# A change to a kernel

A Trainium2 kernel in raw Bass. Each change is traced through the code before it is run; then its result is given, and at the end why.

## The inputs

From the reference program:

~~~python
D_MODEL = 1024
BATCH = 1
SEQ = 512
DEPTH = 1
HEAD_DIM = 128
N_HEADS = D_MODEL // HEAD_DIM
GDN_HEADS = N_HEADS // 2
NSA_HEADS = N_HEADS - GDN_HEADS
GDN_WIDTH = GDN_HEADS * HEAD_DIM
NSA_WIDTH = NSA_HEADS * HEAD_DIM
GDN_CONV = 4
GDN_CHUNK = 64
CMP_BLOCK = 32
CMP_STRIDE = 16
SEL_BLOCK = 64
N_SELECT = 16
WINDOW = 512
Q_BLOCK = 128
D_FF = 2816
FFN_CONV = 3
N_GATES = 3
IN_SPLITS = (GDN_WIDTH, GDN_WIDTH, GDN_WIDTH, GDN_WIDTH, GDN_HEADS, GDN_HEADS,
             NSA_WIDTH, HEAD_DIM, HEAD_DIM, HEAD_DIM, HEAD_DIM, HEAD_DIM, HEAD_DIM,
             N_GATES * NSA_HEADS)
N_IN = 4 * GDN_WIDTH + 2 * GDN_HEADS + NSA_WIDTH + 6 * HEAD_DIM + N_GATES * NSA_HEADS
EPS = 1e-6
NEG_INF = -1e30
FORCE_BONUS = 1e4
CHUNK = 64
N_META = 16
META_PAD = (CHUNK - N_META % CHUNK) % CHUNK
RMS_EPS = 1e-6
GLA_HEADS = 4
GLA_DK = D_MODEL // 8
GLA_DV = D_MODEL // 4
GLA_GATE_RANK = 16
GLA_GATE_NORM = 16.0
GLA_QK = GLA_HEADS * GLA_DK
GLA_VW = GLA_HEADS * GLA_DV
def setup_inputs(seed=0):
    out = dict(first_inputs(seed))
    for name, value in second_inputs(seed + 1).items():
        if name != "x":
            out[name + "_2"] = value
    return out
def setup_inputs(seed=0):
    import zlib
    import numpy as np
    out = dict(_drawn_inputs(seed))
    spreads = {}
    factors = {'norm1_w': 4.274,
     'gdn_out_norm_w': 5.154,
     'nsa_q_norm_w': 8.0,
     'nsa_k_norm_cmp': 29.367,
     'nsa_k_norm_slc': 8.0,
     'nsa_k_norm_win': 8.0,
     'cmp_k_pos': 8.0,
     'cmp_v_pos': 61.259,
     'norm2_w': 3.692,
     'ffn_conv_b': 3.82,
     'gla_b_gate_2': 2.83,
     'gla_norm_w_2': 98.561,
     'ssd_d_2': 200.0,
     'ssd_norm_w_2': 182.304,
     'ln_final_w_2': 22.825,
     'ln_mix_w_2': 3.583,
     'ssd_conv_b_2': 32.753,
     'ln_ffn_w_2': 64.0}
    for name, (base, spread) in spreads.items():
        noise = np.random.default_rng([zlib.crc32(name.encode()), seed]).standard_normal(out[name].shape)
        drawn = base * np.exp(spread * noise) if base else spread * noise
        out[name] = __import__('jax').numpy.asarray(drawn.astype(out[name].dtype))
    for name, factor in factors.items():
        out[name] = (out[name] * factor).astype(out[name].dtype)
    return out
~~~

## The kernel

This version passes the check below. Parts that the changes do not touch are left out, as marked.

~~~python
import concourse.bass as bass
from concourse import mybir
from contextlib import ExitStack
F32 = mybir.dt.float32
R32 = mybir.dt.float32r
U32 = mybir.dt.uint32
B16 = mybir.dt.bfloat16
ALU = mybir.AluOpType
ACT = mybir.ActivationFunctionType
AX = mybir.AxisListType
M, A_, S_ = ALU.mult, ALU.add, ALU.subtract
NEG = -1e30
# ... lines 13 to 19 left out
    def wait_ge(self, mark, v):
        v += mark.base
        if v > self.met.get(mark.sem.name, 0):
            self.e.wait_ge(mark.sem, v)
            self.met[mark.sem.name] = v
    def then_inc(self, ins, mark):
        ins.then_inc(mark.sem, 1)
        self.sent[mark.name] = self.sent.get(mark.name, 0) + 1
        self.end = (mark, self.sent[mark.name])
    def settle(self):
        self.wait_ge(*self.end)
CHAINS = [
    [("ada_w", 2), ("w1", 24), ("at_s", 48), ("kV_mm", 3), ("ff", 68), ("qk_mm", 12), ("glo_mm", 2), ("vt_mm", 16),
     ("gk_t", 4), ("up_mm", 8), ("dt_mm", 1), ("x_mm", 48), ("gb_mm", 8), ("usk", 12), ("us", 8), ("w2", 8),
     ("wq_mm", 16), ("u_t", 128), ("v_mm", 63), ("vd", 8)],
# ... lines 35 to 46 left out
    [("cvs", 12), ("dc_a", 4), ("at_ex", 48), ("c_o", 4), ("fs", 22), ("qk_a", 4), ("vt", 16), ("ga", 16), ("pj_x",
     48), ("gbs", 8), ("mh", 8), ("stg", 96)],
    [("hid", 2), ("me_a", 2), ("g0_sc", 5), ("go_sq", 4), ("fhi", 22), ("gln", 2), ("ge", 8), ("oh", 8), ("dt_x",
     3), ("pj_z", 32)],
    [("me_sq", 1), ("u_sq", 15), ("at_pt", 48), ("go_rt", 4), ("ge_x", 4), ("cv2s", 24)],
    [("u_sr", 5), ("g1_sc", 5), ("go_hi", 4), ("gk_x", 4), ("pj_t", 16)],
    [("w1a", 10), ("g0_ex", 1), ("g2_sc", 5), ("go_c", 8), ("pj_tM", 4)],
    [("at_hi", 16), ("gsq", 8), ("pj_tB", 4)],
# ... lines 55 to 61 stand in the diff
    [("ve_end", 9), ("ijw", 3)],
    [("w1v", 2), ("blk", 2), ("u_rc", 5), ("at_mx", 48), ("state", 3), ("go_lo", 4), ("fg", 22), ("gcum", 1),
     ("gkn", 4), ("ol", 8), ("cv2", 24), ("ml", 8), ("ab", 96)],
    [("cv", 12), ("tm", 5), ("at_p", 48), ("c_vn", 3), ("flo", 22), ("ge_d", 4), ("dt_av", 1), ("xe", 32)],
    [("u_fin", 15), ("at_lo", 16), ("go_m", 4), ("rd", 16), ("gk_d", 4), ("ss", 32)],
    [("me_v", 2), ("kc", 2), ("me_h", 1), ("g0_dv", 21), ("ge_n", 4), ("pj_cb", 4)],
    [("dc_v", 3), ("g1_dv", 21), ("gk_c", 4), ("xd", 32)],
# ... lines 69 to 99 left out
def together(*gens):
    for _ in weave(*gens):
# ... lines 102 to 115 left out
def bc(ap, n):
    a = ap.unsqueeze(2)
    return a.to_broadcast([a.shape[0], a.shape[1], n])
def rep(ap, n):
    a = ap.unsqueeze(1)
    return a.to_broadcast([a.shape[0], n, a.shape[2]])
def flat(ap):
    return ap.rearrange("p a b -> p (a b)")
# ... lines 124 to 129 left out
def const_array():
# ... lines 131 to 152 left out
    for name, a in parts:
        CONST[name] = (off, a.shape[1])
        off += a.shape[1]
    return np.concatenate([a.astype(np.float32) for _, a in parts], axis=1)
# ... lines 157 to 214 left out
def _build(nc, D, ctx):
    s = Sems(nc, ctx)
    def sb(name, shape, dt=F32, c=ctx):
        return c.enter_context(nc.sbuf_tensor(name, shape, dt))
    cst = sb("cst", [128, D["consts"].shape[1]])
    C = {k: cst[:, o:o + n] for k, (o, n) in CONST.items()}
    cols = sb("cols", [128, D["cols"].shape[1]])
# ... lines 222 to 240 left out
    bank = [ctx.enter_context(nc.psum_tensor(f"bank{i}", [128, 512], F32)) for i in range(8)]
# ... lines 242 to 251 left out
    def norm_bufs(i, c):
        return ([sb(f"nt{j}_{i}", [128, 512], F32, c) for j in range(2)],
                [sb(f"nq{j}_{i}", [128, 512], F32, c) for j in range(3)],
# ... lines 255 to 260 left out
    with ExitStack() as ar:
# ... lines 262 to 282 left out
        with ExitStack() as a2:
# ... lines 284 to 287 left out
            PC = sb("PC", [32, 128], F32, a2)
# ... lines 289 to 305 left out
    with ExitStack() as ar:
        oT = sb("oT", [128, 8, 512], F32, ar)
        qk = sb("qk", [128, 8, 512], F32, ar)
        with ExitStack() as am:
# ... lines 310 to 312 left out
            G = sb("G", [128, 4, 512], F32, am)
            kdt = sb("kdt", [128, 2, 512], F32, am)
            msk = sb("msk", [128, 1024], U32, am)
            vm = sb("vm", [16, 1024], F32, am)
# ... lines 317 to 327 left out
    lt, ltm = flat(oT[:, 0:4, :]), oT[:, 4, 0:64]
    g2w = oT[0:16, 5, :]
    glo = flat(oT[:, 6:8, :])[0:16, 0:528]
# ... lines 331 to 371 left out
    dtx, al2, xsm = xd[:, 0:160], flat(sg[:, :, :])[:, 0:256], flat(dg[:, :, :])[0:16, :]
    with ExitStack() as ar:
        sb("choice_lists", [128, 7040], F32, ar)
        pqT = sb("pqT", [128, 16, 512], F32, ar)
        sall = sb("sall", [128, 4, 16, 128], F32, ar)
    IN_SALL = {0: 0, 1: 1, 2: 3, 3: 2}
    gsel = sb("gsel", [128, 2, 128], U32)
    with ExitStack() as ar:
        s_ = sb("s_", [128, 16, 128], F32, ar)
        sr = sb("sr", [128, 128], F32, ar)
        top = sb("top", [128, 16, 16], F32, ar)
        tix = sb("tix", [128, 16, 16], U32, ar)
        tops = [top, cols[:, 0:256].rearrange("p (n k) -> p n k", n=16), top, top]
        tixs = [tix, cst[:, 256:512].bitcast(U32).rearrange("p (n k) -> p n k", n=16), tix, tix]
        Ah = [sb(f"Ah{j}", [128, 4, 128], F32, ar) for j in range(2)]
        Bh = [sb(f"Bh{j}", [128, 4, 128], F32, ar) for j in range(2)]
        ub = [sb(f"ub{j}", [128, 1024], F32, ar) for j in range(2)]
        stage = [sb(f"stage{j}", [128, 128, 64], F32, ar) for j in range(2)]
        gst = [sb(f"gst{j}", [128, ND], F32, ar) for j in range(2)]
    past = CONST["notfirst"][0]
    sel = cst[:, past:past + 384].rearrange("p (c k) -> p c k", c=3)
    red8 = cst[:, past + 384:past + 400].rearrange("p (c k) -> p c k", c=2)
    dot = flat(mT[:, :, :])
    by_h8 = lambda ap: ap.rearrange("p (h k) -> p h k", h=8)
# ... lines 396 to 402 stand in the diff
    eq = flat(s_[:, 0:8, :]).bitcast(B16).rearrange("p (a n) -> p a n", a=16)
    place = cst[:, CONST["lvl0"][0]:CONST["lvl0"][0] + 1024].bitcast(B16).rearrange("p (a n) -> p a n", a=16)
    with ExitStack() as ar:
        gv = [sb(f"gv{j}", [128, 2, ND], F32, ar) for j in range(3)]
        wv = [sb(f"wv{j}", [128, 6, 2, 64], F32, ar) for j in range(3)]
        sb("past_choice", [128, 128], F32, ar)
        sb("ub_kept", [128, 2048], F32, ar)
        ph = [sb(f"ph{j}", [128, 2, ND], R32, ar) for j in range(2)]
        pl = [sb(f"pl{j}", [128, 2, ND], R32, ar) for j in range(2)]
        with ExitStack() as a2:
            ub += [sb(f"ub{j}", [128, 1024], F32, a2) for j in range(2, 6)]
        ub += [flat(s_[:, 8 * j:8 * j + 8, :]) for j in range(2)]
# ... lines 415 to 417 left out
        fin = sb("fin", [128, 8, 512], F32, ar)
# ... lines 419 to 421 left out
    SLOT = {(n, i): k for k, (n, i, _, _) in enumerate(plan)}
# ... lines 423 to 439 left out
    def high(a, q):
# ... lines 441 to 445 left out
        a.then_inc(a.e.activation(wh[q % 2][:, 0:n], ring[k % 4][:, 0:n], ACT.Copy), s("whi"))
# ... lines 447 to 471 left out
    def end_sc(a):
        a.then_inc(a.e.activation(dots[:, 0:1], C["ones"][:, 0:1], ACT.Copy), s("sc_end"))
# ... lines 474 to 478 left out
    def mm(p, out, pairs, start=True, stop=True, check=True):
        for i, (l, r) in enumerate(pairs):
            ins = p.e.matmul(out, l, r, start=start and i == 0, stop=stop and i == len(pairs) - 1,
                             skip_group_check=not check)
        return ins
    def mm3(p, out, pairs, start=True, stop=True, check=True):
        each = []
        for (ah, al), (bh, bl) in pairs:
            each += [(ah, bh), (ah, bl), (al, bh)]
        return mm(p, out, each, start, stop, check)
    def tr(p, out, in_):
        k = in_.shape[0]
# ... lines 491 to 524 left out
    def run(g):
        for _ in g:
# ... lines 527 to 532 left out
    def on_all_rows(p, out, r):
        for j in range(4):
            ins = p.e.matmul(out[:, 128 * j:128 * j + 128], r[:, j:j + 1].to_broadcast([128, 128]), ident, start=j == 0,
# ... lines 536 to 589 left out
    def norm_high(a, i, shift=None):
        nt, nq, nr = nb[i]
        for k in range(8):
            a.wait_ge(s("nq"), 8 * i + k + 1)
            if shift is None:
                ins = a.e.activation(hh[:, k, 16:528], nq[k % 3][:, :], ACT.Copy)
# ... lines 596 to 604 left out
    def norm_ve(v, i, src, wcol, shift=None, out=None):
# ... lines 606 to 615 left out
        for k in range(8):
            if out is not None:
                v.then_inc(stt(v.e, out[:, k, :], src[:, k, :], wcol[:, k:k + 1], bank[6][:, :], M, M), s("fin"))
# ... lines 619 to 630 left out
    def ada_ve(v, i, k0, k1):
# ... lines 632 to 636 left out
        for k in range(k0, k1):
# ... lines 638 to 642 left out
            v.then_inc(ins, s("ada_sum") if k == 7 else s("ve"))
        gone("ada", i, s("ada_sum"), ada_at[i])
    def ada_pe(p, i):
        p.wait_ge(s("ada_sum"), ada_at[i])
# ... lines 647 to 708 left out
    def units_pe(p, x):
# ... lines 710 to 712 left out
        for j in range(lo, hi):
            T, c = unit[j][0].shape[1], 4 * (j - lo)
# ... lines 715 to 720 left out
    def units_all(p, x):
        lo, hi = UNITS[x]
        p.wait_ge(s("u_sr"), x + 1)
        for j in range(lo, hi):
            T, c = unit[j][0].shape[1], 4 * (j - lo)
# ... lines 726 to 729 left out
            else:
                ins = p.e.matmul(bank[4 + j % 3][:, 0:T], ur[0:T, c:c + 1].to_broadcast([T, 128]), ident[0:T, 0:T],
                                 start=True, stop=True)
            p.then_inc(ins, s("u_all"))
    def units_square(a, x):
        for j in range(*UNITS[x]):
# ... lines 736 to 738 left out
            a.then_inc(a.e.activation(rs[j % 4][:, 0:src.shape[1]], src, ACT.Square), s("u_sq"))
    def units_at(x):
        lo, hi = UNITS[x]
        T = unit[lo][0].shape[1]
        return (slice(0, 128), slice(0, 4 * (hi - lo)), unit[lo][1]) if T == 512 else (slice(0, T), slice(0, 1), unit[lo][1])
    def units_root(a, x):
        r, c, _ = units_at(x)
# ... lines 746 to 755 left out
    def units_scale(v, x):
        for j in range(*UNITS[x]):
            src, _, fac = unit[j]
            v.wait_ge(s("u_all"), j + 1)
            v.then_inc(stt(v.e, src, src, fac, bank[4 + j % 3][:, 0:src.shape[1]], M, M), s("u_fin"))
# ... lines 761 to 785 left out
        v.then_inc(v.e.tensor_tensor(blk[:, 0:16, :], src[:, :, 0:31], bc(pos[:, 0:16], 31), A_), s("ve"))
# ... lines 787 to 791 left out
    def decay_pe(p):
        g16 = flat(sm["g"][:, :, :])
# ... lines 794 to 815 left out
    def decay_ve(v):
# ... lines 817 to 828 left out
        v.then_inc(v.e.tensor_copy(flat(sm["gc"][:, :, :]), bank[3][:, 0:16]), s("ve"))
        v.then_inc(v.e.tensor_copy(flat(sm["gt"][:, :, :]), bank[3][:, 16:32]), s("ve"))
# ... lines 831 to 845 left out
    def meta_high(a):
        a.wait_ge(s("me_v"), 2)
        a.then_inc(a.e.activation(hh[:, :, 0:16], q16[:, :, :], ACT.Copy), s("me_a"))
# ... lines 849 to 862 left out
    def win1_pe(p):
        for n in dense(p, "win1", 0, 24, 2, 8, hk, h_ready(0), lambda n: bank[n % 3][:, :],
# ... lines 865 to 878 left out
            for x, at in enumerate((8, 12, 17, 19, 22)):
                if n == at:
# ... lines 881 to 883 left out
                if n == at + 2:
# ... lines 885 to 901 left out
    def win1_sc(a):
# ... lines 903 to 928 left out
        for n in range(14, 24):
            a.wait_ge(s("w1"), n + 1)
            if n < 16:
                ins = a.e.activation(kk2[:, n - 14, :], bank[n % 3][:, :], ACT.Copy)
            elif n < 20:
                ins = a.e.activation(nsq[:, n - 16, :], bank[n % 3][:, :], ACT.Copy)
# ... lines 935 to 1053 left out
    def lane_pe(p, j):
        t = chunk(j)
        for _ in range(j):
            yield
        for i, what in enumerate(LANE):
# ... lines 1059 to 1064 left out
            elif what == "g":
                ins = four(p, ps, lambda h: [(sm["g"][:, j, h:h + 1].to_broadcast([128, 128]), C["upper"])])
            elif what == "beta":
                ins = four(p, ps, lambda h: [(sm["beta"][:, j, h:h + 1].to_broadcast([128, 128]), ident)])
# ... lines 1069 to 1086 left out
    def lane_sc(a, j):
        t, sc = chunk(j), s(f"g{j}_sc")
        ps = quad(bank[j][:, :])
        def by_head(out, by, last):
            for h in range(4):
                ins = a.e.activation(out[:, h, :], ps[:, h, :], ACT.Copy, scale=sm[by][:, j, h:h + 1])
            a.then_inc(ins, sc if last else s("sc"))
        for _ in range(j):
            yield
        for i, what in enumerate(LANE):
# ... lines 1097 to 1110 left out
            elif what == "X0":
                a.then_inc(a.e.activation(t["X"], ps, ACT.Copy), sc)
            elif what == "w":
                a.then_inc(a.e.activation(t["wT"][:, :, :], ps, ACT.Copy), sc)
            else:
                a.then_inc(a.e.activation(t["u"][:, :, :], ps, ACT.Copy), sc)
    def lane_ve(v, j):
        t, dv = chunk(j), s(f"g{j}_dv")
        ps = quad(bank[j][:, :])
        tt = v.e.tensor_tensor
        AT, XT, Y, X = t["AT"][:, :, :], t["XT"][:, :, :], t["Y"][:, :, :], t["X"]
        for _ in range(j):
# ... lines 1123 to 1154 left out
    CHAIN_AT = {x: n for n, x in enumerate(CHAIN) if x}
    def chain_pe(p):
        lanes_read(p)
        for at in CHAIN:
            yield
            if at is None:
                continue
            what, mt = at
# ... lines 1163 to 1178 left out
            elif what == "norm":
# ... lines 1180 to 1182 left out
                p.then_inc(column_sums(p, bank[3], flat(t["XT"][:, :, :]), True), s("go_mm"))
# ... lines 1184 to 1188 left out
    def chain_high(a, x):
# ... lines 1190 to 1195 left out
        ins = a.e.activation(wh[q % 2][:, c], ring[k % 4][:, c], ACT.Copy)
# ... lines 1197 to 1205 left out
    def chain_sc(a):
        for n in range(len(CHAIN)):
# ... lines 1208 to 1210 left out
            for mt in range(4):
                t, at = chunk(mt), CHAIN_AT["norm", mt]
                if n == CHAIN_AT["out", mt]:
                    a.wait_ge(s("co_mm"), mt + 1)
                    a.then_inc(a.e.activation(t["out"], quad(bank[2][:, :]), ACT.Copy), s("c_o"))
                    a.settle()
                    a.then_inc(a.e.activation(t["XT"][:, :, :], t["out"], ACT.Square), s("go_sq"))
                if n == at + 1:
                    a.wait_ge(s("go_rc"), mt + 1)
                    a.then_inc(a.e.activation(gor[:, mt, :], gor[:, mt, :], ACT.Sqrt), s("go_rt"))
                if n == CHAIN_AT["all", mt] + 1:
                    a.wait_ge(s("go_m"), mt + 1)
                    a.then_inc(a.e.activation(hh[:, 0:4, 16 + 128 * mt:144 + 128 * mt], t["out"], ACT.Copy), s("go_hi"))
    def chain_ve(v):
        tt = v.e.tensor_tensor
        for n, step in enumerate(CHAIN):
# ... lines 1227 to 1229 left out
            for mt in range(4):
                t, at = chunk(mt), CHAIN_AT["norm", mt]
# ... lines 1232 to 1246 left out
                if n == at:
# ... lines 1248 to 1251 left out
                    v.then_inc(v.e.reciprocal(r, r), s("go_rc"))
# ... lines 1253 to 1278 left out
    def attn_pe(p):
        for n in range(51):
# ... lines 1281 to 1305 left out
            if n >= 5 and n % 3 == 2:
# ... lines 1307 to 1314 left out
                pairs = [(vcmp[0:31, :], PC[0:31, 0:128])]
                pairs += [(tm[:, j, 128 * b:128 * b + 128], PT[b][:, 128 * j:128 * j + 128])
                          for b in range(2) for j in range(mt + 1)]
                p.then_inc(mm(p, pm[:, 128:256], pairs, check=False), s("at_pv"))
# ... lines 1319 to 1323 left out
    def attn_sc(a):
        for n in range(51):
# ... lines 1326 to 1332 left out
            if 2 <= n < 50:
# ... lines 1334 to 1338 left out
                if br == 0:
                    ins = a.e.activation(PC[0:31, 0:128], bank[6][0:31, 0:128], ACT.Copy)
                else:
                    ins = a.e.activation(PT[br - 1][:, 0:L], bank[6][:, 0:L], ACT.Copy)
                a.then_inc(ins, s("at_pt"))
            if n >= 5 and n % 3 == 2:
# ... lines 1345 to 1347 left out
                a.then_inc(a.e.activation(hh[:, 4 + h, 16 + 128 * mt:144 + 128 * mt], pm[:, 128:256], ACT.Copy), s("at_hi"))
# ... lines 1349 to 1359 left out
                v.then_inc(v.e.tensor_reduce(s4[:, 0:1], ps[:, 0:span_of(n)], AX.X, ALU.max), s("ve"))
# ... lines 1361 to 1404 left out
    def ff_read(z):
        if z < 8:
            return s("r1"), z + 1
        half, n = divmod(z - 8, 30)
        return (s("fc"), 22 * half + n + 1) if n < 22 else (s("rd"), 8 * half + n - 21)
# ... lines 1410 to 1435 left out
    def ffn_sc(a):
        arrive(a, 3)
        r1 = lambda k: (s("r1"), k + 1)
        for i in range(3):
            next_high(a, "wout1", i)
            for k in (2 * i, 2 * i + 1):
                norm_square(a, 1, x1, k, r1)
# ... lines 1443 to 1449 left out
        for half in range(2):
            for n in range(22):
                t = 22 * half + n
                if n % 2 == 0:
                    a.wait_ge(s("fc"), t + 1)
                    a.then_inc(a.e.activation(fcv[t % 6][:, :], fcv[t % 6][:, :], ACT.Silu), s("fs"))
                else:
# ... lines 1457 to 1459 left out
                    a.then_inc(a.e.activation(ffh[:, n // 2, :], fcv[t % 6][:, :], ACT.Copy), s("fhi"))
# ... lines 1461 to 1478 left out
    def ffn_ve(v):
        arrive(v, 3)
        v.wait_ge(s("x1"), 16)
        for n in range(8):
            res_ve(v, n, n, 16, s("r1"))
# ... lines 1484 to 1489 left out
        for half in range(2):
            for n in range(22):
# ... lines 1492 to 1500 left out
                v.then_inc(stt(v.e, c[:, 2:512], ps[:, 0:510], w[:, 0:1], c[:, 2:512], M, A_), s("fc"))
# ... lines 1502 to 1518 left out
    def gla_in_pe(p):
        p.wait_ge(s("me_h"), 1)
        for i in range(4):
            w = tiles(take(p, "qk2", i), 2, 8)
            for y in range(2):
# ... lines 1524 to 1533 left out
                elif n >= 4:
                    for x in range(2):
                        m = 2 * n - 8 + x
                        if m >= 4:
                            p.wait_ge(s("qk_v"), m - 3)
# ... lines 1539 to 1541 left out
        for x in range(2):
            p.wait_ge(s("qk_v"), 5 + x)
            p.then_inc(mm3(p, bank[4 + x][:, 0:264], [(w(0, k), hk2(k, x)) for k in range(8)]), s("glo_mm"))
        gone("glow", 0, s("glo_mm"), 2)
        def decays():
            p.wait_ge(s("g2w"), 16)
            for h in range(4):
                p.wait_ge(*((s("glo"), 2) if h < 2 else (s("G"), h - 1)))
                p.then_inc(mm(p, bank[4 + h % 2][:, :], [(g2w[:, 128 * h:128 * h + 128], glo[:, 16:528])]), s("G_mm"))
            for h in range(4):
                ins = mm(p, bank[7][:, 256 + 16 * h:272 + 16 * h], [(g2w[:, 128 * h:128 * h + 128], glo[:, 0:16])],
                         check=False)
            p.then_inc(ins, s("G_mm"))
        for i in range(4):
# ... lines 1556 to 1563 left out
            if i == 0:
                p.wait_ge(s("qk_v"), 8)
                decays()
            elif i == 1:
                p.wait_ge(s("G"), 5)
            else:
                p.wait_ge(s("vm"), i - 1)
            p.then_inc(mm3(p, bank[6 + i % 2][:, 0:256], [(mk(k), w(k)) for k in range(8)]), s("vm_mm"))
            gone("v2", i, s("vm_mm"), i + 1)
    def gla_in_sc(a):
        arrive(a, 4)
        for n in range(4):
            a.wait_ge(s("qk_mm"), n + 1)
            a.then_inc(a.e.activation(qk[:, n, :], bank[n % 4][:, :], ACT.Copy, scale=128 ** -0.5), s("qk_a"))
# ... lines 1578 to 1583 left out
        for i in range(4):
            for j in range(4):
                a.wait_ge(s("vt_mm"), 4 * i + j + 1)
                a.then_inc(a.e.activation(vt[:, j, 256 * i:256 * i + 256], bank[j][:, 0:256], ACT.Copy), s("vt"))
# ... lines 1588 to 1596 left out
    def gla_in_ve(v):
# ... lines 1598 to 1600 left out
        for m in range(8):
            n, ps = 4 + m // 2, bank[4 + m % 4]
            v.wait_ge(s("qk_mm"), 5 + m)
            if m % 2 == 0:
                v.then_inc(v.e.tensor_copy(km[:, n - 4, :], ps[:, 0:16]), s("ve"))
                v.then_inc(v.e.tensor_copy(qk[:, n, 0:248], ps[:, 16:264]), s("qk_v"))
            else:
                v.then_inc(v.e.tensor_copy(qk[:, n, 248:512], ps[:, 0:264]), s("qk_v"))
            if m % 4 == 3:
                next_low(v, "qk2", n // 2)
        for x in range(2):
            v.wait_ge(s("glo_mm"), x + 1)
            v.wait_ge(s("xsp"), 16)
            v.then_inc(v.e.tensor_copy(glo[:, 264 * x:264 * x + 264], bank[4 + x][0:16, 0:264]), s("glo"))
        next_low(v, "glow", 0)
        for h in range(4):
            v.wait_ge(s("G_mm"), h + 1)
            v.then_inc(ts(v.e, G[:, h, :], bank[4 + h % 2][:, :], cc["bgate"][:, h:h + 1], A_), s("G"))
# ... lines 1619 to 1621 left out
        v.then_inc(ins, s("G"))
        first = gprep_ve(v, 0)
        for i in range(4):
            v.wait_ge(s("vm_mm"), i + 1)
            v.then_inc(v.e.tensor_copy(vm[:, 256 * i:256 * i + 256], bank[6 + i % 2][0:16, 0:256]), s("vm"))
# ... lines 1627 to 1635 left out
    def logs_sc(a):
        a.wait_ge(s("xsp"), 16)
        a.wait_ge(s("G"), 5)
        parts = ((lt, flat(G[:, :, :])), (ltm, flat(Gm[:, :, :])))
# ... lines 1640 to 1647 left out
    def logs_ve(v):
        parts = ((lt, flat(G[:, :, :])), (ltm, flat(Gm[:, :, :])))
# ... lines 1650 to 1656 left out
        for h in range(4):
            v.then_inc(v.e.tensor_tensor_scan(G[:, h, :], C["notfirst"], lt[:, 512 * h:512 * h + 512], 0.0, M, A_),
# ... lines 1659 to 1664 left out
    def gprep_sc(a, h):
# ... lines 1666 to 1668 left out
        a.then_inc(a.e.activation(eG, G[:, h, :], ACT.Exp), s("ge"))
        a.then_inc(a.e.activation(eN, G[:, h, :], ACT.Exp, scale=-1.0), s("ge"))
# ... lines 1671 to 1678 left out
    def gprep_ve(v, h):
        tt = v.e.tensor_tensor
        qh, kh, qe = qk[:, h, :], qk[:, 4 + h, :], E[f"qe{h % 2}"][:, :]
        Gh3 = by8(G[:, h, :])
# ... lines 1683 to 1692 left out
        v.then_inc(v.e.tensor_copy(glg[h % 2][:, :].unsqueeze(2), by8(eG)[:, :, 63:64]), s("ve"))
        v.settle()
        v.then_inc(tt(by8(eN), Gh3[:, :, 63:64].to_broadcast([128, 8, 64]), Gh3, S_), s("ge_d"))
# ... lines 1696 to 1707 left out
    def gscan_pe(p):
        p.wait_ge(s("vm"), 4)
# ... lines 1710 to 1728 left out
        for h in range(5):
# ... lines 1730 to 1740 left out
            if here:
# ... lines 1742 to 1748 left out
                p.then_inc(mm(p, bank[1][:, 0:256], [(kdmt[:, :], vm[:, 256 * h:256 * h + 256])]), s("gS0_mm"))
# ... lines 1750 to 1790 left out
    def gscan_sc(a):
        def copied(b, dv):
            a.wait_ge(s("go_mm2"), 2 * b + dv + 1)
            a.then_inc(a.e.activation(oT[:, 2 * b + dv, :], bank[4 + dv][:, :], ACT.Copy), s("go_c"))
# ... lines 1795 to 1823 left out
        for k in range(8):
            a.wait_ge(s("om"), k + 1)
            a.then_inc(a.e.activation(oh[:, k, :], oT[:, k, :], ACT.Copy), s("oh"))
            yield
        yield
    def gscan_ve(v):
# ... lines 1830 to 1894 left out
        for k in range(9):
            if k < 8:
# ... lines 1897 to 1899 left out
                v.then_inc(v.e.tensor_tensor(oT[:, k, :], oT[:, k, :], og[:, k, :], M), s("om"))
# ... lines 1901 to 1904 left out
    def gates_pe(p):
        for t in range(16):
# ... lines 1907 to 1911 left out
            else:
                p.wait_ge(s("vm"), t + 3)
# ... lines 1914 to 1936 left out
    def upgla_pe(p):
        run(dense(p, "upgla", 0, 8, 2, 8, lambda k: (oh[:, k, :], ol[:, k, :]), lambda k: (s("ol"), k + 1),
                  lambda n: bank[n % 4][:, :], lambda n: (s("up"), n - 3) if n >= 4 else None, s("up_mm"), 0))
# ... lines 1940 to 1950 left out
    def gla_ve(v):
# ... lines 1952 to 1955 left out
        for n in range(8):
            v.wait_ge(s("up_mm"), n + 1)
            v.then_inc(v.e.tensor_tensor(ya[:, n, :], ya[:, n, :], bank[n % 4][:, :], M), s("up"))
# ... lines 1959 to 1969 left out
    def dense_read(p, T):
        if T < 0:
            p.wait_ge(s("up"), 7 + T)
# ... lines 1973 to 1982 left out
    def project_pe(p, T):
# ... lines 1984 to 1991 left out
        if T == 6:
            p.wait_ge(s("up"), 8)
            p.wait_ge(s("dt_av"), 1)
            p.then_inc(mm(p, bank[3][:, 0:160], [(C["cum64"], flat(av[:, :, :]))], check=False), s("dt_c"))
            p.then_inc(mm(p, bank[3][:, 160:320], [(C["same64"], flat(av[:, :, :]))], start=False, check=False), s("dt_c"))
# ... lines 1997 to 2058 left out
    def project_sc(a, T):
        g, i = (T - 1) // 20, (T - 1) % 20
        if 0 <= T - 1 < 80:
            ps = bank[(T - 1) % 2]
            if i < 12:
# ... lines 2064 to 2067 left out
                else:
                    a.wait_ge(s("raw0"), 2)
                a.then_inc(a.e.activation(raw[n % 2][:, 3 + 264 * x:267 + 264 * x], ps[:, 0:264], ACT.Copy), s("pj_x"))
# ... lines 2071 to 2096 left out
    def decays_sc(a, T):
        x = dtx.rearrange("p (a b) -> p a b", a=5)
        if T == 1:
            a.wait_ge(s("dt_v"), 1)
# ... lines 2101 to 2108 left out
        if T == 8:
            a.wait_ge(s("dt_v"), 2)
            a.then_inc(a.e.activation(x, x, ACT.Exp), s("sc"))
            a.then_inc(a.e.activation(eac[:, :, :], ac[:, 0:4, :], ACT.Exp), s("sc"))
        if T == 9:
            a.wait_ge(s("dt_e"), 1)
            a.then_inc(a.e.activation(flat(eal[:, :, :]), bank[5][:, 0:256], ACT.Exp), s("dt_x"))
    def project_turn_sc(a, g, i):
        xsg, Bt, ps = sets[g % 2]["xsg"], sets[g % 2]["Bt"], bank[2]
        if i in (6, 8, 10, 12):
# ... lines 2119 to 2122 left out
            a.then_inc(a.e.activation(xsg[:, :, 128 * n:128 * n + 128], quad(ps[:, :]), ACT.Copy), s("pj_t"))
        elif i == 14:
# ... lines 2125 to 2129 left out
            a.then_inc(a.e.activation(xsm, ps[0:16, :], ACT.Copy), s("pj_tM"))
        elif i == 16:
            a.wait_ge(s("tB_mm"), g + 1)
            a.then_inc(a.e.activation(Bt[:, :, :], quad(ps[:, :]), ACT.Copy), s("pj_tB"))
        elif i == 18:
# ... lines 2135 to 2137 left out
            a.then_inc(a.e.activation(Bm[:, :], ps[0:16, 0:128], ACT.Copy), s("pj_tBm"))
    def project_ve(v, T):
        tt = v.e.tensor_tensor
# ... lines 2141 to 2160 left out
        if T < 80 and i == 15:
            half = lambda ap, q: ap.rearrange("p (m c t) -> p m c t", m=4, c=2)[:, :, q, :]
            v.wait_ge(s("cv2s"), 6 * g + 6)
            for q in range(2):
                v.then_inc(v.e.tensor_copy(half(sets[g % 2]["CTm"][:, q, :], q), half(CTg[:, 16:528], q)), s("ctm"))
# ... lines 2166 to 2168 left out
    def decays_ve(v, T):
        tt = v.e.tensor_tensor
        x = dtx.rearrange("p (a b) -> p a b", a=5)
        a2 = al2.rearrange("p (a b) -> p a b", a=4)
        if T == 1:
# ... lines 2174 to 2179 left out
            v.then_inc(tt(dtt[0:16, 4, :], bank[4][0:16, 128:160], cc["dtb2"][0:16, :], A_), s("dt_v"))
# ... lines 2181 to 2190 left out
        if T == 7:
            v.wait_ge(s("dt_c"), 2)
            v.then_inc(v.e.tensor_copy(flat(ac[:, :, :]), bank[3][:, 0:160]), s("ve"))
            v.settle()
            v.then_inc(ts(v.e, nac[:, :, :], ac[:, 0:4, :], -1.0, M), s("ve"))
            v.then_inc(tt(dtx, bank[3][:, 160:320], flat(ac[:, :, :]), S_), s("dt_v"))
# ... lines 2197 to 2203 left out
            v.then_inc(v.e.tensor_copy(te[:, 8, :], x[:, 4, :]), s("ve"))
    def scan_pe(p, t, o):
# ... lines 2206 to 2212 left out
        def inter(q):
            c = 2 * j + q
            p.wait_ge(s("ss"), 8 * g + c + 1)
            if q == 0:
                p.wait_ge(s("ctm"), 2 * g + 2)
# ... lines 2218 to 2224 left out
        elif o == 0:
# ... lines 2226 to 2231 left out
            for q in range(2):
                for h in range(4):
                    hx = 8 * g + 4 * q + h
                    ins = mm(p, bank[3 + q][:, 128 * h:128 * h + 128],
                             [(av[:, j, hx:hx + 1].to_broadcast([128, 128]), C["cum64"])], start=h == 0, check=False)
# ... lines 2237 to 2268 left out
    def scan_sc(a, t, o):
# ... lines 2270 to 2289 left out
        elif j == 3 and fin_at(g, o):
            for n in fin_at(g, o):
# ... lines 2292 to 2296 left out
                a.then_inc(a.e.activation(fin_place(g, n)[:, 0, :], fin_bank(g, n)[:, :], ACT.Copy,
# ... lines 2298 to 2306 left out
        tt = v.e.tensor_tensor
# ... lines 2308 to 2392 left out
    def ssd_ve(v):
        for r in raw:
            v.then_inc(v.e.memset(r[:, 0:3], 0.0), s("raw0"))
# ... lines 2396 to 2441 left out
    def out2_sc(a):
        for i in range(6):
            next_high(a, "upssd", i)
        for n in range(8):
            a.wait_ge(s("gm"), n + 1)
            a.then_inc(a.e.activation(hh[:, n, 16:528], mt[n % 3][:, :], ACT.Copy), s("mh"))
# ... lines 2448 to 2450 left out
        r2 = lambda k: (s("r2"), k + 1)
        for i in range(3):
            next_high(a, "wout2", i)
            for k in (2 * i, 2 * i + 1):
                norm_square(a, 3, x2, k, r2)
        norm_square(a, 3, x2, 6, r2)
        norm_table(a)
        norm_square(a, 3, x2, 7, r2)
# ... lines 2459 to 2462 left out
    def out2_ve(v):
        tt = v.e.tensor_tensor
# ... lines 2465 to 2471 left out
        for n in range(8):
# ... lines 2473 to 2476 left out
            v.then_inc(tt(m, m, ya2[:, n, :], A_), s("gm"))
# ... lines 2478 to 2484 left out
        for n in range(8):
            v.wait_ge(s("w2"), n + 1)
            v.then_inc(tt(x2[:, n, :], x2[:, n, :], ob[n][:, :], A_), s("r2"))
# ... lines 2488 to 2494 left out
    def score_part(p, n):
        if n == 0:
            p.wait_ge(s("subk"), 16)
        p.wait_ge(s("pq"), n + 1)
        if n >= 4:
            p.wait_ge(s("sco"), n - 3)
        for j in range(4):
            x = IN_SALL[j]
            ins = mm(p, bank[4 + n % 4][:, 128 * x:128 * x + 128], [(pqT[:, n, 128 * j:128 * j + 128], s_[:, n, :])],
                     start=j == 0, check=False)
        p.then_inc(ins, s("sco_mm"))
    def score_pe(p):
        for n in dense(p, "wq", 0, 16, 2, 8, hk, h_ready(3), lambda n: bank[n % 4][:, :],
                       lambda n: (s("pq"), n - 3) if n >= 4 else None, s("wq_mm"), 0):
            if n >= 2:
                score_part(p, n - 2)
        score_part(p, 14)
        score_part(p, 15)
# ... lines 2513 to 2518 stand in the diff
                scores_sc(a, n - 2)
# ... lines 2520 to 2526 stand in the diff
        a.then_inc(a.e.activation(sall[:, :, n, :], quad(bank[4 + n % 4][:, :]), ACT.Copy), s("sco"))
    def top16(v, vals, idx, src, scratch):
        v.settle()
        v.then_inc(v.e.max(vals[:, 0:8], src), s("ve"))
        v.settle()
        v.then_inc(v.e.max_index(idx[:, 0:8], vals[:, 0:8], src), s("ve"))
        v.then_inc(v.e.match_replace(scratch, vals[:, 0:8], src, -3e38), s("ve"))
        v.settle()
        v.then_inc(v.e.max(vals[:, 8:16], scratch), s("ve"))
        v.settle()
        v.then_inc(v.e.max_index(idx[:, 8:16], vals[:, 8:16], scratch), s("ve"))
    def early_ve(v, n):
# ... lines 2539 to 2572 stand in the diff
            v.wait_ge(s("sload"), 16 * (j - EARLY + 1))
            for n in range(16):
                top16(v, top[:, n, :], tix[:, n, :], s_[:, n, :], sr[:, 0:128])
                if n % 2:
                    yield
# ... lines 2578 to 2598 stand in the diff
            v.then_inc(ts(v.e, digit[x], pix[:, :, :], by, op), s("ve"))
        v.settle()
        by_kh = lambda ap: ap.rearrange("p (k h) -> p h k", h=8)
        v.then_inc(stt(v.e, by_kh(paf[0]), digit[1], -12.0, digit[0], A_, ALU.max), s("ve"))
        v.then_inc(stt(v.e, digit[2].bitcast(F32), pix[:, :, :], 64.0, digit[2], ALU.is_lt, M), s("ve"))
        v.settle()
        v.then_inc(tt(by_kh(paf[1]), digit[2].bitcast(F32), digit[3], A_), s("ve"))
        yield
        for c in range(2):
# ... lines 2608 to 2612 left out
            v.then_inc(tt(e4, e4, keys[:, c].unsqueeze(2).to_broadcast([128, 16, 16, 8]), M), s("ve"))
# ... lines 2614 to 2620 left out
            v.then_inc(tt(by_h8(sel[:, c, :]), by_kh(eq[:, 0, :]), by_kh(eq[:, 1, :]), A_), s("seld"))
            yield
        w3 = sel[:, 2, :].rearrange("p (h k) -> p h k", h=8)
        v.then_inc(tt(w3, best[:, :, :], best[:, :, 0:1].to_broadcast([128, 8, 16]), S_), s("wdf"))
        v.wait_ge(s("wex"), j + 1)
        v.then_inc(v.e.tensor_reduce(red8[:, 0, :], w3, AX.X, A_), s("ve"))
# ... lines 2627 to 2635 left out
    def top_sy(y, j):
        if j >= EARLY:
            y.wait_ge(s("seld"), 2 * j)
# ... lines 2639 to 2644 left out
    def hot_pe(p, j):
# ... lines 2646 to 2658 left out
        for t, q in quads(j):
# ... lines 2660 to 2662 left out
            for z in range(4):
                ins = mm(p, bank[5 + t % 3][:, 128 * z:128 * z + 128], [(Ah[t % 2][:, z, :], Bh[t % 2][:, z, :])],
# ... lines 2665 to 2668 left out
    def hot_sc(a, j):
        for _ in range(5):
# ... lines 2671 to 2674 left out
        for t, q in quads(j):
# ... lines 2676 to 2679 left out
            a.then_inc(a.e.activation(place[:, :, 4 * (q % 16):4 * (q % 16) + 4].rearrange("p j t -> p t j"),
                                      quad(bank[5 + t % 3][:, :]), ACT.Copy), s("stg"))
            yield
        yield
    def hot_ve(v, j):
        for _ in range(3):
# ... lines 2686 to 2691 left out
        for t, q in quads(j):
            if t >= 2:
                v.wait_ge(s("ab_mm"), t - 1)
            v.e.tensor_tensor(Bh[t % 2][:, :, :], rep(C["iota"], 4), bc(ijw[:, 1, 4 * q:4 * q + 4], 128), ALU.is_equal)
            for z in range(4):
                k = 4 * q + z
                ins = v.e.tensor_scalar(Ah[t % 2][:, z, :], C["iota"], ijw[:, 0, k:k + 1], ijw[:, 2, k:k + 1],
# ... lines 2699 to 2701 left out
        for _ in range(3):
# ... lines 2703 to 2721 left out
    def choose(turn, top, hot, rows, start):
        yield from turn
        yield from top(0)
        yield from top(1)
        yield from weave((hot(1), 1), (top(2), 0.75), (rows(ROWS[0], ROWS[1]), 0.4))
        yield from weave((hot(2), 1), (top(3), 0.75), (rows(ROWS[1], ROWS[2]), 0.4))
# ... lines 2728 to 2730 left out
    def turn_idle():
        for _ in range(8):
            yield
    def rows_idle(n0, n1):
        for _ in range(n0, n1):
# ... lines 2736 to 2786 left out
        next_low(v, "u", 63)
    def u_sy(y):
        for t in range(128):
            if t % 2 == 0:
                loads(y, "u", t // 2, t // 2 + 1)
            yield
# ... lines 2793 to 2799 stand in the diff
        a.wait_ge(s("ssp0"), 16)
        together((u_sc(a), 1), (choose_sc(a), CHOOSE))
    def experts_ve(v):
        arrive(v, 9)
        next_low(v, "u", 0)
        together((u_ve(v), 1), (choose_ve(v), CHOOSE))
    vbank = [bank[(4 + d) % 8] for d in range(8)]
# ... lines 2807 to 2829 left out
    def upper(a, i):
# ... lines 2831 to 2833 left out
        a.then_inc(a.e.activation(ph[i % 2][:, :, :], gv[i % 3][:, :, :], ACT.Copy), s("ph"))
# ... lines 2835 to 2846 left out
    def turn_sc(a):
        yield
        yield
        for x in range(2):
            a.wait_ge(s("hT_mm"), x + 1)
            a.then_inc(a.e.activation(hT[:, 4 * x:4 * x + 4, :], quad(bank[4 + x][:, :]), ACT.Copy), s("hT"))
        for _ in range(6):
# ... lines 2854 to 2859 left out
    def gather_po(g):
        g.wait_ge(s("gsel"), 2)
        for n in range(256):
            if n == RT:
                g.wait_ge(s("wst0"), WST[0])
            if n == ROWS[2] + 2:
                g.wait_ge(s("seld"), 8)
# ... lines 2867 to 2873 left out
            g.e.indirect_dma_start(ub[b][:, :], None, D["urow" if n < 128 else "vrow"],
                                   bass.IndirectOffsetOnAxis(gsel[:, 0, n % 128:n % 128 + 1], 0)
                                   ).then_inc(s(f"ub{b}").sem, 16)
    GATHER_AT = [range(RU + (256 - RU) * i // 61, RU + (256 - RU) * (i + 1) // 61) if i < 61 else () for i in range(64)]
    def gather_ve(v, n):
        b, m = ub_of(n), n % 128
        u = ub[b][:, :]
        if n == 0:
            v.wait_ge(s("hT"), 2)
        v.wait_ge(s(f"ub{b}"), 16 * (sum(ub_of(k) == b for k in range(n)) + 1))
# ... lines 2884 to 2905 left out
    def start_idle():
        for _ in range(7):
            yield
    def start_sy(y):
# ... lines 2910 to 2912 left out
        for _ in range(4):
# ... lines 2914 to 2916 left out
    def start_sc(a):
        for _ in range(6):
# ... lines 2919 to 2922 left out
    def start_ve(v):
        for _ in range(5):
# ... lines 2925 to 2963 left out
    def v_ve(v):
# ... lines 2965 to 2979 left out
        norm_ve(v, 4, x3, cc["lnfin"], out=fin)
    def v_sy(y):
# ... lines 2982 to 2988 left out
        for d in range(8):
            y.wait_ge(s("fin"), d + 1)
            y.e.dma_start(D["out"][:, d, :], fin[:, d, :]).then_inc(s("out").sem, 16)
# ... lines 2992 to 3028 left out
    def sync(e):
# ... lines 3030 to 3054 left out
        y.e.dma_start(xd_, x1[:, :, :]).then_inc(s("xsp").sem, 16)
        arrive(y, 4)
        y.e.dma_start(msk[:, :], D["masks"]).then_inc(s("msk").sem, 16)
        y.wait_ge(s("xsp"), 16)
# ... lines 3059 to 3077 left out
        for n in range(8):
            y.wait_ge(s("up"), n + 1)
# ... lines 3080 to 3089 left out
        y.wait_ge(s("ctm"), 8)
# ... lines 3091 to 3113 left out
        y.wait_ge(s("gm"), 8)
        y.e.dma_start(s_[:, :, :], D["subk"][0].rearrange("p (a n) -> p a n", a=16)).then_inc(s("subk").sem, 16)
        y.wait_ge(s("r2"), 8)
        y.e.dma_start(xd_, x2[:, :, :]).then_inc(s("xsp").sem, 16)
        loads(y, "wq", 1, 8)
        y.wait_ge(s("sco"), 16)
        for j in (2, 3):
            y.e.dma_start(sd_[j], flat(sall[:, IN_SALL[j], :, :])).then_inc(s(f"ssp{j % 2}").sem, 16)
        together((u_sy(y), 1), (choose_sy(y), CHOOSE))
# ... lines 3123 to 3133 left out
def _layout(I):
    import numpy as np
    f = {k: np.asarray(v) for k, v in I.items()}
    g = {k: (v[0] if v.shape[0] == 1 else v) for k, v in f.items()}
    def fm(W, per):
        K, N = W.shape
        a = W.reshape(K // 128, 128, N // 128 // per, per, 128)
        return np.ascontiguousarray(a.transpose(2, 1, 3, 0, 4)).reshape(N // 128 // per, 128, -1)
    def tmj(W, n):
        K, N = W.shape
# ... lines 3144 to 3161 left out
    up = g["ffn_w_up"].reshape(1024, 2, 22, 128).transpose(0, 2, 1, 3).reshape(1024, 5632)
    o["wup"] = fm(up, 2)
# ... lines 3164 to 3210 left out
    for name, a in parts:
        COLS[name] = (off, a.shape[1])
        off += a.shape[1]
    o["cols"] = np.ascontiguousarray(np.concatenate([a for _, a in parts], axis=1))
# ... lines 3215 to 3218 left out
def kernel(**inputs):
# ... lines 3220 to 3226 left out
    for name, a in arrays.items():
        D[name] = nc.dram_tensor("in_" + name, a.shape, _mybir.dt.from_np(a.dtype), kind="ExternalInput").ap()
# ... lines 3229 to 3233 left out
~~~

## The check

Each version is built for the chip and then run in the instruction-level simulator with its race detector on. The run must end, and the outputs must be finite and agree with the reference within bounds. A version can fail by a data race, a semaphore race, a deadlock, NaN or inf, wrong values, a read of memory that it has not written, or a refusal by the build. The simulator fills memory that was never written with NaN and refuses most reads of bytes that still belong to an earlier tile. The race detector takes semaphore waits and drains, with what follows from them, as order. Queue order serves between TensorE's matmuls and transposes, except in the row-tile case below; on another engine it does not order a compute instruction's write after an earlier compute instruction's read, whatever the distance. It also counts as data races, when nothing orders them, two engines on one PSUM bank and 32-partition quadrant, reads included; two matmuls from different row tiles of one tiling mode into one bank and quadrant; and two Pool instructions in which different Q7 cores both read or both write the same 16 partitions, the cores being counted from each operand's start partition. A wait on an engine's compute instruction covers its earlier compute instructions. Most reads of SBUF or PSUM bytes last written under another tensor's name are refused, padding included.

## Change 1, to the kernel above

~~~diff
--- before.py
+++ after.py
@@ -55,7 +55,7 @@
     [("g1_ex", 1), ("g3_sc", 5), ("grt", 4), ("pj_tBm", 4)],
     [("g2_ex", 1), ("g3_ex", 1), ("sga", 16)],
     [("ve", 1261), ("fin", 8)],
-    [("ada_sum", 22), ("go_rc", 4), ("r1", 8), ("fc", 44), ("qk_v", 8), ("glo", 2), ("G", 5), ("vm", 4), ("om", 8), ("up", 8), ("raw0", 2), ("dt_v", 2), ("ctm", 8), ("gm", 8), ("r2", 8), ("pq", 16), ("seld", 8),
+    [("ada_sum", 22), ("go_rc", 4), ("r1", 8), ("fc", 44), ("qk_v", 8), ("glo", 2), ("G", 5), ("vm", 4), ("om", 8), ("up", 8), ("raw0", 2), ("dt_v", 2), ("ctm", 8), ("gm", 8), ("r2", 8), ("seld", 8),
      ("gw", 64), ("fr", 8)],
     [("mods", 1), ("nq", 32), ("wdf", 4), ("pl", 64)],
     [("h", 32), ("wsel", 4)],
@@ -396,7 +396,10 @@
     spare = hlu[:, :, 16:16 + GT]
     ijw = spare[:, 0:3, :]
     paf = [spare[:, 3 + c, 0:64].bitcast(B16) for c in range(2)]
-    best, pix = by_h8(spare[:, 5, :]), by_h8(spare[:, 6, :].bitcast(U32))
+    bests = [by_h8(Bh[0][:, 2 * j, :]) for j in range(2)] + [by_h8(spare[:, 5, :])] * 2
+    pixs = [by_h8(Bh[0][:, 2 * j + 1, :].bitcast(U32)) for j in range(2)] + [by_h8(spare[:, 6, :].bitcast(U32))] * 2
+    early = [[ub[0][:, 112 * h:112 * h + 112] for h in range(8)],
+             [flat(Ah[h // 4][:, :, :])[:, 112 * (h % 4):112 * (h % 4) + 112] for h in range(8)]]
     hT = hhu[:, :, 16:16 + GT]
     cand = flat(s_[:, 0:7, :]).rearrange("p (h c) -> p h c", h=8)
     digit = [by_h8(s_[:, 8 + x, :].bitcast(U32)) for x in range(4)]
@@ -2513,6 +2516,10 @@
     def score_sc(a):
         arrive(a, 8)
         for n in range(16):
+            if n == 0:
+                a.wait_ge(s("xsp"), 32)
+            a.wait_ge(s("wq_mm"), n + 1)
+            a.then_inc(a.e.activation(pqT[:, n, :], bank[n % 4][:, :], ACT.Copy), s("pq"))
             if n >= 2 and n % 2 == 0:
                 next_high(a, "wq", n // 2 - 1)
             if n >= 2:
@@ -2520,7 +2527,6 @@
         next_high(a, "wq", 7)
         scores_sc(a, 14)
         scores_sc(a, 15)
-        a.wait_ge(s("xsp"), 32)
         end_sc(a)
     def scores_sc(a, n):
         a.wait_ge(s("sco_mm"), n + 1)
@@ -2539,34 +2545,49 @@
         v.wait_ge(s("sco"), n + 1)
         for j in range(2):
             top16(v, tops[j][:, n, :], tixs[j][:, n, :], sall[:, IN_SALL[j], n, :], sr[:, 0:128])
+    def early_pairs_ve(v, j, h):
+        v.settle()
+        pairs = tops[j][:, 2 * h:2 * h + 2, :]
+        for a0, a1, nb_, at in ((0, 4, 16, 0), (4, 16, 4, 64)):
+            shape = [128, a1 - a0, nb_]
+            v.then_inc(v.e.tensor_tensor(early[j][h][:, at:at + (a1 - a0) * nb_].rearrange("p (a b) -> p a b", b=nb_),
+                                         pairs[:, 0, a0:a1].unsqueeze(2).to_broadcast(shape),
+                                         pairs[:, 1, 0:nb_].unsqueeze(1).to_broadcast(shape), A_), s("ve"))
+        top16(v, bests[j][:, h, :], pixs[j][:, h, :], early[j][h], sr[:, 0:112])
+    def early_turn_ve(v, n):
+        early_ve(v, n)
+        if n == 1:
+            v.wait_ge(s("xsp"), 32)
+        if n % 2:
+            for j in range(2):
+                if n // 2 < EARLY_HEADS[j]:
+                    early_pairs_ve(v, j, n // 2)
     def score_ve(v):
         arrive(v, 8)
         v.then_inc(v.e.tensor_copy(place, bc(C["iota"][:, 0:16], 128)), s("ve"))
         for n in range(16):
-            v.wait_ge(s("wq_mm"), n + 1)
-            v.wait_ge(s("xsp"), 32)
-            v.then_inc(v.e.tensor_copy(pqT[:, n, :], bank[n % 4][:, :]), s("pq"))
             if n % 2:
                 next_low(v, "wq", n // 2)
             if n >= 3:
-                early_ve(v, n - 3)
+                early_turn_ve(v, n - 3)
         for n in range(13, 16):
-            early_ve(v, n)
+            early_turn_ve(v, n)
         end_ve(v)
     EARLY = 2
+    EARLY_HEADS = 8, 4, 0, 0
     def top_idle(j):
-        for _ in range((11 if j >= EARLY else 0) + 1 + 8 + 1 + 6 + 1):
+        for _ in range((11 if j >= EARLY else 0) + 8 - EARLY_HEADS[j] + 1 + 1 + 6 + 1):
             yield
     def top_sc(a, j):
         w3 = sel[:, 2, :].rearrange("p (h k) -> p h k", h=8)
-        for _ in range((11 if j >= EARLY else 0) + 1 + 8 + 1 + 6):
+        for _ in range((11 if j >= EARLY else 0) + 8 - EARLY_HEADS[j] + 1 + 1 + 6):
             yield
         a.wait_ge(s("wdf"), j + 1)
         a.then_inc(a.e.activation(w3, w3, ACT.Exp), s("wex"))
         yield
     def top_ve(v, j):
         tt = v.e.tensor_tensor
-        top, tix = tops[j], tixs[j]
+        top, tix, best, pix = tops[j], tixs[j], bests[j], pixs[j]
         if j >= EARLY:
             for _ in range(3):
                 yield
@@ -2578,21 +2599,27 @@
         v.settle()
         if j == 0:
             v.wait_ge(s("hT_mm"), 2)
-        pairs = top[:, :, :].rearrange("p (h c) k -> p h c k", c=2)
-        for a0, a1, nb_, at in ((0, 4, 16, 0), (4, 16, 4, 64)):
-            shape = [128, 8, a1 - a0, nb_]
-            v.then_inc(tt(cand[:, :, at:at + (a1 - a0) * nb_].rearrange("p h (a b) -> p h a b", b=nb_),
-                          pairs[:, :, 0, a0:a1].unsqueeze(3).to_broadcast(shape),
-                          pairs[:, :, 1, 0:nb_].unsqueeze(2).to_broadcast(shape), A_), s("ve"))
-        v.settle()
+        if j >= EARLY:
+            pairs = top[:, :, :].rearrange("p (h c) k -> p h c k", c=2)
+            for a0, a1, nb_, at in ((0, 4, 16, 0), (4, 16, 4, 64)):
+                shape = [128, 8, a1 - a0, nb_]
+                v.then_inc(tt(cand[:, :, at:at + (a1 - a0) * nb_].rearrange("p h (a b) -> p h a b", b=nb_),
+                              pairs[:, :, 0, a0:a1].unsqueeze(3).to_broadcast(shape),
+                              pairs[:, :, 1, 0:nb_].unsqueeze(2).to_broadcast(shape), A_), s("ve"))
+            v.settle()
         keys = flat(top[:, 0:8, :]).bitcast(B16)[:, 0:256].rearrange("p (c a h) -> p c a h", c=2, a=16)
         for c in range(2):
             v.then_inc(v.e.tensor_copy(keys[:, c].rearrange("p a h -> p h a"),
                                        tix[:, :, :].rearrange("p (h c) k -> p h c k", c=2)[:, :, c, :]), s("ve"))
         yield
-        for h in range(8):
-            top16(v, best[:, h, :], pix[:, h, :], cand[:, h, :], sr[:, 0:112])
-            yield
+        if j < EARLY:
+            for h in range(EARLY_HEADS[j], 8):
+                early_pairs_ve(v, j, h)
+                yield
+        else:
+            for h in range(8):
+                top16(v, best[:, h, :], pix[:, h, :], cand[:, h, :], sr[:, 0:112])
+                yield
         v.settle()
         for x, (op, by) in enumerate(((ALU.logical_shift_right, 4), (ALU.logical_shift_right, 2), (ALU.bitwise_and, 12),
                                       (ALU.bitwise_and, 3))):
@@ -2793,7 +2820,7 @@
             y.wait_ge(s("ge_u"), t + 1)
             y.e.dma_start(gd_[t // 2][:, t % 2, :], gst[t % 2][:, :]).then_inc(s(f"gst{t % 2}").sem, 16)
             yield
-    CHOOSE = 1.14
+    CHOOSE = 1.09
     def experts_pe(p):
         together((u_pe(p), 1), (choose_pe(p), CHOOSE))
     def experts_sc(a):
~~~

### Trace

1. Hunks, in order.
 - `CHAINS`: `("pq", 16)` leaves the chain that runs from `ada_sum` to `fr`. The line `[("ve", 1261), ("fin", 8)]` is unchanged context.
 - Buffers: `best`/`pix` become lists. For j = 0, 1 they are rows 0..3 of `Bh[0]`. `early[0]` lies in `ub[0]`, `early[1]` in `Ah[0]`/`Ah[1]`, in pieces of 112.
 - `score_sc`: the `pqT` copies move to ScalarE, with waits on `xsp` 32 and `wq_mm`.
 - `early_pairs_ve`, `early_turn_ve`: pair sums and `top16` during scoring. `score_ve` loses its copies and its waits on `wq_mm` and `xsp`.
 - `EARLY_HEADS = 8, 4, 0, 0`; yields change in `top_idle` and `top_sc`.
 - `top_ve`: for j < 2 the whole-tile `cand` is replaced by per-head work for the remaining heads.
 - `CHOOSE` goes from 1.14 to 1.09.

2. Chain of `pq`. The increments are now ScalarE's, so keeping `pq` in VectorE's chain would mix engines, and removing it avoids that. `seld` and the later names get lower bases, and their increments follow the same sum. How an unlisted name obtains its semaphore is left out.

3. Sizes. Each head has 4·16 + 12·4 = 112 values. `early[0]` needs 896 of `ub[0]`'s 1024. `early[1]` needs 448 of each `Ah`'s 512. `best` needs 8·16 = 128, one `Bh` row. The two output pieces end at 64 and 112. All operands are SBUF operands of VectorE, and there is no new allocation.

4. Does this space overlap live `pqT`? In the arena, `s_` 2048 + `sr` 128 + `top` 256 + `tix` 256 + `Ah` 1024 + `Bh` 1024 + `ub` 2048 = 6784 floats. The other arena reserves `choice_lists` of 7040 floats before `pqT`. The new accesses stay below it, so this closes.

5. Is `x2` spilled before these bytes are written? ScalarE waits `xsp` 32 at n = 0, then sends `pq` 1. `score_part(0)` waits `pq` 1, ScalarE then sends `sco` 1, and `early_ve(0)` waits for `sco` 1. That orders `top` after the spill. Pair work begins at n = 1 with its own `v.wait_ge(s("xsp"), 32)`. This closes.

6. PSUM in scoring. Tile 0 goes to bank 0, tile 4 again to bank 0 after `pq` 1, tile 15 to bank 3 after `pq` 12. ScalarE reads after `wq_mm` n+1. Scores use banks 4..7 behind `sco`. No two engines share a bank unordered.

7. Can ScalarE and TensorE deadlock? At n = 2 ScalarE waits `wq_mm` 3 before `next_high(a, "wq", 0)`. Tile 2 belongs to weight piece 1. If that call made piece 1, this would stall. The body of `next_high` is left out. The old VectorE order called `next_low(v, "wq", 0)` only after `wq_mm` 2, when piece 0 was done, and `wh[q % 2]` has two buffers. That suits a call which refills piece 0's buffer with piece 2. No stall is shown by printed lines.

8. Same-engine hazards. `early_pairs_ve` begins with `v.settle()`, covering the writes of `tops`. `top16` settles before reading `early[j][h]` and between each result and its use. The next `sr` write follows further settles. At n = 1 head 0 is processed, at n = 7 head 3 for both j, at n = 15 head 7 for j = 0 only.

9. Does `keys` destroy needed pairs? It covers 256 bf16, 128 floats, which is `top[:, 0:8]`, heads 0..3. For j = 0 all 8 heads are done. For j = 1 the remaining heads 4..7 read rows 8..15, which are untouched. `Bh[0]` and `Ah` are overwritten by `hot(1)` only after `top(0)` and `top(1)` in `choose`. This closes.

10. Yields. For j = 0: 8 − 8 + 1 + 1 + 6 in `top_sc`. In `top_ve` the head loop yields 8 − `EARLY_HEADS[j]` times. The counts move together.

11. Count of `ve`. `top16` sends 5. Before, j = 0 sent 2 pair increments plus 8·5 = 42, and j = 1 sent 42. Now each head sends 2 + 5 = 7, so j = 0 sends 56 and j = 1 sends 4·7 early plus 4·7 late = 56. The growth is 14 + 14 = 28. The moved copies sent `pq`, not `ve`, so nothing offsets it. j = 2, 3 are unchanged, and so are `early_ve` and the `keys` copies.

12. Does the constant 1261 still matter? `wait_ge` does `v += mark.base`, while `then_inc` adds 1 to the shared `mark.sem`. `fin` follows `ve` in its chain, so by the chain's layout its base is 1261. The old kernel passed: with fewer than 1261 `ve` increments the last `fin` wait would never be met, and with more it would pass early. The old total was therefore 1261, and the new one is 1289. Plain `ve` waits have base 0 and remain right.

13. Consequence at the end. `y.wait_ge(s("fin"), d + 1)` waits for 1262 at d = 0, 1265 at d = 3 and 1269 at d = 7. VectorE reaches all of these through `ve` increments, before `norm_ve(v, 4, ..., out=fin)` sends its first `fin` at 1290. `y.e.dma_start(D["out"][:, d, :], fin[:, d, :])` is thus released while `fin[:, d, :]` is not ordered after its `stt`. Even the count that d = 7 waits for is reached 20 increments before the last `ve`. The Trainium skill's DMA page says that a semaphore wait happens on the issuing sequencer before dispatch and that the DMA engines do not wait themselves, so nothing else holds the read back. The unprinted waits in `v_sy` are no per-d wait on `fin`.

14. Weighing. Space, banks, key overlap and settle order close, and the weight refill question stays open. The certain fault is the stale `("ve", 1261)`: the output DMAs read `fin` with no order against VectorE's writes. The expected report is a data race on `fin`. The same early read could be reported as unwritten or foreign bytes, and an unseen count check in the builder could refuse it first, but the printed lines give the unordered pair.

Verdict before the run: it fails with a data race (chance of passing: 4 in 100).

### Result

The version read memory that it had not written, or went out of bounds.

~~~text
RuntimeError: Attempt to read data for sbuf tensor fin (id: 245) accessed memory that's potentially conflicting with
  - stage1 (line 218, 
~~~

## Trying a fix

Steps 11 to 13 found this fault. The tensor `fin` in the message (id 245) is what step 13's output DMAs read too soon; `stage1`, the last name before the cut, holds the conflicting bytes. The repair supplies step 12's base of 1289.

~~~diff
--- before.py
+++ after.py
@@ -55,5 +55,5 @@
     [("g1_ex", 1), ("g3_sc", 5), ("grt", 4), ("pj_tBm", 4)],
     [("g2_ex", 1), ("g3_ex", 1), ("sga", 16)],
-    [("ve", 1261), ("fin", 8)],
+    [("ve", 1289), ("fin", 8)],
     [("ada_sum", 22), ("go_rc", 4), ("r1", 8), ("fc", 44), ("qk_v", 8), ("glo", 2), ("G", 5), ("vm", 4), ("om", 8), ("up", 8), ("raw0", 2), ("dt_v", 2), ("ctm", 8), ("gm", 8), ("r2", 8), ("seld", 8),
      ("gw", 64), ("fr", 8)],
~~~

With 1289 as the base, the wait for `fin` d + 1 asks for 1290 + d, which only the matching `fin` increment reaches, so each output DMA follows its write. If the 28 is miscounted, the last wait deadlocks or the early read returns. The moved `pq` copies and the reused `Bh[0]`, `Ah` and `ub[0]` could still hide a second fault, but the printed order supports them, so passing is likely. Chance of passing: 88 in 100.

The patched version passed the check.

The run confirms the base of 1289 under this check; it was not run on a chip. The patch cures the fault: each output DMA again waits for its own `fin` increment. No order beyond that is added and no part of the change is given up. No other printed constant needs the same mending. The moved `pq` copies, the reused buffers and the new `CHOOSE` passed only together, so none is proven alone.

## Why change 1 failed

The deciding rule is base plus count on one shared semaphore, and it comes from the code: `wait_ge` does `v += mark.base`, while `then_inc` adds 1 whichever name sends it. The lines that turn `CHAINS` into bases are left out; that `fin` takes its base from the count printed for `ve` is borne out by the pass of a patch that changes this number alone. Before the change, the printed constant matched the number of `ve` increments, so no `ve` increment could meet a wait on `fin`. The bytes are unwritten as `fin` when the released DMA reads them, so a chip could send stale data to the output.

The trace in hindsight. Steps 11 to 13 reached the cause. Step 14 went wrong in the class: "The expected report is a data race on `fin`." It ranked a read of foreign bytes second, though step 13 had the DMA released before the first `stt` into `fin`. The check's text says that most reads of bytes last written under another tensor's name are refused, and `stage` and `fin` stand in successive arenas, so an output DMA's read that runs before any write of `fin` is met as such a refusal.

Step 12 inferred the old total of 1261 from the pass; the patched version's 1289 agrees with 1261 + 28. Step 7's open question on `next_high` is answered for the simulator only: the patched version keeps those lines and ends. Step 2 rightly found no fault in the removal of `pq`.

To carry over. When a change adds or removes increments on a name that precedes another in a shared semaphore chain, recount them against the printed constant. If the early-released read can run before the first write of reused space, forecast a refused read ahead of a data race.
